# A change to a kernel

A Trainium2 kernel in raw Bass. Each change is traced through the code before it is run; then its result is given, and at the end why.

## The inputs

From the reference program:

~~~python
D_MODEL = 1024
BATCH = 1
SEQ = 256
DEPTH = 2
CHUNK = 64
EPS = 1e-6
N_A = DEPTH // 2
N_B = DEPTH - N_A
A_CHUNK = 128
A_DFF = 2 * D_MODEL
A_GROUPS = 8
A_GROUP_DIM = A_DFF // A_GROUPS
B_HEADS = 16
B_HEAD_DIM = D_MODEL // B_HEADS
N_LEFT_CHUNKS = 8
BAND = (N_LEFT_CHUNKS + 1) * CHUNK
MAX_REL = 256
ATTN_SCALE = B_HEAD_DIM ** -0.5
NEG_INF = -1e30
FFN_HIDDEN = -(-8 * D_MODEL // (3 * 256)) * 256
DEPTH_2 = 1
MEM_LEN = 256
HEAD_DIM = 64
NSA_HEADS = 8
NSA_KV_HEADS = 2
NSA_GROUP = NSA_HEADS // NSA_KV_HEADS
SB_HEADS = 8
MIX_WIDTH = (NSA_HEADS + SB_HEADS) * HEAD_DIM
CMP_LEN = 32
CMP_STRIDE = 16
CMP_HIDDEN = 256
SEL_BLOCK = 64
SEL_TOPK = 16
WINDOW = 512
Q_BLOCK = 128
ROT_DIM = HEAD_DIM // 4
ROPE_THETA = 500000.0
MEM_HEADS = 4
D_FF = 2816
NORM_EPS = 1e-6
NEG = -1e30
FORCE_SCORE = 1e4
KV_W = NSA_KV_HEADS * HEAD_DIM
IN_COLS = sum(IN_SPLITS)
_drawn_inputs = setup_inputs
def setup_inputs(seed=0):
    out = dict(first_inputs(seed))
    for name, value in second_inputs(seed + 1).items():
        if name != "x":
            out[name + "_2"] = value
    return out
def setup_inputs(seed=0):
    import zlib
    import numpy as np
    out = dict(_drawn_inputs(seed))
    spreads = {}
    factors = {'a_sgu_norm': 5.47,
     'kv_norm': 8.0,
     'b_norm': 8.0,
     'b_rel_bias': 5.303,
     'ffn_norm': 2.988,
     'nsa_q_norm_2': 8.0,
     'nsa_kc_norm_2': 8.0,
     'nsa_ks_norm_2': 8.0,
     'nsa_kw_norm_2': 8.0,
     'cmp_pos_k_2': 8.0,
     'cmp_pos_v_2': 3.128,
     'mem_x_norm_2': 8.0,
     'mem_kv_norm_2': 8.0,
     'mem_q_norm_2': 8.0,
     'mem_k_norm_2': 8.0,
     'ffn2_norm_2': 3.257}
    for name, (base, spread) in spreads.items():
        noise = np.random.default_rng([zlib.crc32(name.encode()), seed]).standard_normal(out[name].shape)
        drawn = base * np.exp(spread * noise) if base else spread * noise
        out[name] = __import__('jax').numpy.asarray(drawn.astype(out[name].dtype))
    for name, factor in factors.items():
        out[name] = (out[name] * factor).astype(out[name].dtype)
    return out
~~~

## The kernel

This version passes the check below. Parts that the changes do not touch are left out, as marked.

~~~python
import itertools
from contextlib import ExitStack
import concourse.bass as bass
import numpy as np
from concourse import mybir
ACT = mybir.ActivationFunctionType
ALU = mybir.AluOpType
AX = mybir.AxisListType
F32 = mybir.dt.float32
F32R = mybir.dt.float32r
I32 = mybir.dt.int32
D = 1024
# ... lines 13 to 30 left out
    def inc(self, name, *key, by=1):
        sem = self.sem(name)
        if self.counting:
            assert self.owner.setdefault(name, self.engine) is self.engine, name
            self.count[name] = self.count.get(name, 0) + by
            assert (name, key) not in self.value, (name, key)
            self.value[name, key] = self.count[name]
        return sem, by
# ... lines 39 to 44 left out
    def at(self, name, *key):
        return self.sem(name), 0 if self.counting else self.value[name, key]
# ... lines 47 to 96 left out
def flat(a):
    return a[:, :, :].rearrange("p a b -> p (a b)")
def half_of(parts, t):
    return [a[:, :, 128 * t:128 * t + 128] for a in parts]
def block(nc, io, out):
    ctx = ExitStack()
    sig = Signals(lambda name: ctx.enter_context(nc.semaphore(name)))
    at, inc, landed, also = sig.at, sig.inc, sig.landed, sig.also
    base = 16512
    K = 1024
# ... lines 107 to 114 left out
    xT = (mem("xThi", [128, 8, 256], F32R, o + 8 * K), mem("xTlo", [128, 8, 256], F32R, o + 16 * K))
# ... lines 116 to 126 left out
    PS = [ctx.enter_context(nc.psum_tensor(f"ps{i}", [128, 512], F32)) for i in range(8)]
    GB, XB, DB = (0, 1), (2, 3), ((4, 5), (6, 7))
    MB = ((1, 5), (6, 7))
    gain = lambda i: gains[:, 8 * i:8 * i + 8]
    columns, widths = {}, [0]
    def stat(*key, n=1):
        if key not in columns:
            columns[key] = widths[0]
            widths[0] += n
            assert widths[0] <= 608
        return stats[:, columns[key]:columns[key] + n]
# ... lines 138 to 195 left out
    kmT = put("kmT", [128, 2, 256])
# ... lines 197 to 243 left out
    mq = [put(f"q{t}", [128, 4, 64]) for t in range(2)]
    mqT = put("qT", [128, 2, 256])
    msb = [put(f"sb{i}", [128, 4, 256]) for i in range(2)]
    mPT = [put(f"PT{i}", [128, 4, 128]) for i in range(2)]
# ... lines 248 to 250 left out
    def tensor(e):
        nth = itertools.count()
        take = lambda: next(nth)
# ... lines 254 to 257 left out
        def turn(bank, srcs, *key):
            for i, s in enumerate(srcs):
                m = e.transpose(PS[bank][:, 128 * i:128 * i + 128], s, ident[:, :])
            m.then_inc(*inc("turned", *key))
        def turn_x(S, t, h, bank):
            turn(bank, [x[t][:, 512 * h + 128 * i:512 * h + 128 * i + 128] for i in range(4)], "x", S, t, h)
# ... lines 264 to 266 left out
        def project(key, bank, parts, pair, cols=512, kts=range(8), normed=None, last=False, ends=(0, 7)):
# ... lines 268 to 284 left out
        def project_T(key, bank, parts, pair, first, done=()):
# ... lines 286 to 297 left out
        def down_bank(h, bank, parts, us, kts, first, last, fresh=False):
# ... lines 299 to 313 left out
        def ahead(steps, n):
            for _ in range(n):
                next(steps, None)
        def finish(steps):
            for _ in steps:
                pass
        def enter(S, before, tail, first, spare=DB[0]):
# ... lines 321 to 412 left out
        def ffn(k, S, before, tail, hook=None, enter=enter):
# ... lines 414 to 462 left out
        def attention(tail):
# ... lines 464 to 503 left out
            wo = []
# ... lines 505 to 508 left out
            def scores(g):
                e.wait_ge(*at("akT", g))
                e.wait_ge(*at("aqT", g))
                for i in range(0, 4, 2):
                    for part in range(2):
                        for j in (i, i + 1):
                            if part == 0:
                                if g and j < 3:
                                    e.wait_ge(*at("attr", g - 1, j))
                            p = slice(64 * (j % 2), 64 * (j % 2) + 64)
                            ps = PS[S_banks[j]]
                            q, k = a_qT[g % 2][p, j // 2, :], a_kT[g % 2][p, j // 2, :]
                            if part == 0:
                                e.matmul(ps[:, 0:256], q[:, 128:256], k, start=True, stop=True)
                            else:
                                e.matmul(ps[:, 256:384], q[:, 0:128], k[:, 0:128], start=True, stop=True).then_inc(*inc("product", "as", g, j))
            def mix(g):
                def turn_p(j):
                    e.wait_ge(*at("apn", g, j))
                    if j > 1 or g:
                        e.wait_ge(*(at(f"apt{j % 2}", g, j - 2) if j > 1 else at(f"apt{j % 2}", g - 1, j + 2)))
                    turn(XB[j % 2], [a_s[j][:, 128 * i:128 * i + 128] for i in range(3)], "ap", g, j)
# ... lines 531 to 562 left out
        def mem_keys():
            banks = XB[1], GB[0]
# ... lines 565 to 580 left out
        def mixer(tail):
# ... lines 582 to 608 left out
            def turn_h1(n):
# ... lines 610 to 613 left out
                m.then_inc(*inc("turned", "h1", n))
# ... lines 615 to 652 left out
            def nsa_turn(f, j):
# ... lines 654 to 662 left out
                m.then_inc(*inc("turned", "n1", f, j))
            def stick_sums(f):
                for j in range(2):
# ... lines 666 to 668 left out
                    e.wait_ge(*(at("zsum", f - 1, j) if f else at("zm", 3, j)))
# ... lines 670 to 673 left out
            def nsa_mix(f):
# ... lines 675 to 684 left out
                e.wait_ge(*(at("olo", f - 1) if f else at("SV", 0)))
# ... lines 686 to 729 left out
            e.transpose(PS[1][:, 0:30], kraw[:, :, :].rearrange("p a b -> p (a b)"), ident[0:30, 0:30]).then_inc(*inc("turned", "key"))
# ... lines 731 to 737 left out
            wo = {}
            def out_steps(t, h, fs, first, last, fresh=False, done=()):
                for which, parts in ((0, oT), (1, oS)):
                    lhs = [a[:, :, 128 * t:128 * t + 128] for a in parts]
                    m = down_bank(h, MB[t][h], lhs, [wo.get(2 * which + i) for i in range(2)], fs, first and which == 0, last and which == 1, fresh)
                    if which == 0:
                        yield
                if last:
                    m.then_inc(*inc("product", "sum", "m", t, h))
                    used(*done)
                elif done:
                    m.then_inc(*inc("product", "used", done[0]))
                    used(*done[1:])
# ... lines 751 to 772 left out
            nsa_scores(3, 1)
            nsa_turn(2, 1)
            wo.update({i: take() for i in (0, 2)})
            finish(out_steps(0, 0, [0], True, False, True))
            stick_sums(3)
            nsa_mix(2)
            nsa_turn(3, 0)
            e.wait_ge(*at("olo", 1))
            finish(out_steps(0, 0, [1], False, False))
            stick_mix(2)
            nsa_turn(3, 1)
            finish(out_steps(0, 1, [0, 1], True, False))
# ... lines 785 to 804 stand in the diff
                e.wait_ge(*at("mqe", t))
# ... lines 806 to 822 stand in the diff
                    for i in range(2):
                        for j in range(2):
# ... lines 825 to 861 stand in the diff
                yield
                e.wait_ge(*at("molo", 1))
                for h in range(2):
                    m = down_bank(h, DB[1][h], half_of(moT, 1), wo, range(2), True, True)
                    m.then_inc(*inc("product", "sum", "c", 1, h))
                used(*wo)
            return tail()
# ... lines 869 to 877 stand in the diff
            for h in range(2):
                e.wait_ge(*at("res", before, 1, h))
                turn_x(S, 1, h, DB[0][h])
            first(range(4, 8))
        tail = gmlp()
        tail = ffn(0, "f0", "g", tail)
        tail = attention(tail)
# ... lines 885 to 891 stand in the diff
        nth = itertools.count()
        def split_part(i, p):
            cs = parts_of(i)[p]
            e.wait_ge(*at(raw_name(i, p), i))
            dst = unsplit[slot_of[i]] if i in whole else slots[slot_of[i]][0]
            e.activation(dst[:, cs], raw_cols(i, cs), ACT.Copy).then_inc(*inc("whi", i, p))
        def split(n=1):
            for _ in range(n):
                i = next(nth)
                if i == 27:
                    e.wait_ge(*at("product", "mix", 3, 1))
                elif i == 76:
                    e.wait_ge(*at("product", "aq", 3))
                elif i == 163:
                    e.wait_ge(*at("product", "smix", 3))
                elif i == 168:
                    e.wait_ge(*at("product", "sum", "m", 1, 1))
                elif slot_before[i] is not None:
                    e.wait_ge(*at("product", "used", slot_before[i]))
                for p in range(len(parts_of(i))):
                    split_part(i, p)
        def scaled_hi(S, t, h, parts=xT):
            e.wait_ge(*at("xmul", S, t, h))
            e.activation(parts[0][:, 4 * h:4 * h + 4, 128 * t:128 * t + 128], tmp[h][:, :, :], ACT.Copy).then_inc(*inc("xhi", S, t, h))
        def square_sum(S, t, src, cols=D):
            e.activation(junk[:, 0:cols], src, ACT.Square, accum_out=stat("ss", S, t)).then_inc(*inc("ssq", S, t))
        def squares(name, key, dst, src):
            e.activation(dst, src, ACT.Square).then_inc(*inc("sq", name, *key))
        def copy(dst, src, name, *key, scale=1.0):
            e.activation(dst, src, ACT.Copy, scale=scale).then_inc(*inc(name, *key))
        def enter(S, before):
            for h in range(2):
                scaled_hi(S, 0, h)
            e.wait_ge(*at("res", before, 0, 1))
            square_sum(S, 0, x[0][:, :])
            for h in range(2):
                scaled_hi(S, 1, h)
        def enter_second(S, before):
            e.wait_ge(*at("res", before, 1, 1))
            e.wait_ge(*at("ssq", S, 0))
            square_sum(S, 1, x[1][:, :])
        def gmlp():
            e.wait_ge(*at("pool", "mhalf"))
            e.activation(stat("first use"), stat("mhalf"), ACT.Gelu)
# ... lines 936 to 952 left out
            for c in range(4):
                for t in range(2):
                    e.wait_ge(*at("product", "v", c, t))
                    if c == 0:
                        e.wait_ge(*at("pool", "rstd", "g", t))
                    else:
                        e.wait_ge(*at("vlo", c - 1, t))
                    e.activation(ub[t][:, :], PS[GB[t]][:, :], ACT.Gelu, scale=stat("r", "g", t)).then_inc(*inc("gelu", "v", c, t))
# ... lines 961 to 966 left out
                    e.activation(junk[:, 0:512], ub[t][:, :], ACT.Square, accum_out=stat("vss", c, t)).then_inc(*inc("vsq", c, t))
# ... lines 968 to 971 left out
            def u_gelu(c, t):
                e.wait_ge(*at("product", "u", c, t))
                e.wait_ge(*(at("turned", "uv", c - 1, t) if c else at("vlo", 3, t)))
                e.activation(ub[t][:, :], PS[GB[t]][:, :], ACT.Gelu, scale=stat("r", "g", t)).then_inc(*inc("gelu", "u", c, t))
            def hi(c, t):
                e.wait_ge(*at("turned", "uv", c, t))
                if c > 1:
                    e.wait_ge(*at("product", "down", "g", c - 1, t))
                elif c == 1:
                    e.wait_ge(*at("product", "down", "g", 0, t))
                copy(flat(uvT[t][0]), PS[XB[1]][:, :], "uvhi", c, t)
# ... lines 983 to 991 left out
        def ffn(S, at_chunk, second):
            def gated(c, t):
                e.wait_ge(*at("product", "gu", S, c, t))
                if c == 0:
                    e.wait_ge(*at("pool", "rstd", S, t))
                else:
                    e.wait_ge(*at("hid", S, c - 1, t))
                e.activation(sil[t][:, :], PS[GB[t]][:, 0:256], ACT.Silu, scale=stat("r", S, t)).then_inc(*inc("silu", S, c, t))
            def hi(c, t):
                e.wait_ge(*at("turned", "hid", S, c, t))
                if c:
                    e.wait_ge(*at("product", "down", S, c - 1, t))
                copy(flat(hT[t][0]), PS[XB[t]][:, 0:256], "hidhi", S, c, t)
# ... lines 1005 to 1015 left out
        def attention():
# ... lines 1017 to 1019 left out
            def keep_v(g, t):
                e.wait_ge(*at("product", "av", g, t))
                if g == 0:
                    e.wait_ge(*at("pool", "rstd", "a", t))
# ... lines 1024 to 1033 left out
            def exps(g):
                nm, sm = stat("anm", g, n=8), stat("asm", g, n=8)
                for i in (0, 2):
                    e.wait_ge(*at("anm", g, i))
                    for j in (i, i + 1):
                        for c, cs in enumerate((slice(0, 256), slice(256, 384))):
                            k = 2 * j + c
                            m = e.activation(a_s[j][:, cs], a_s[j][:, cs], ACT.Exp, bias=nm[:, k:k + 1], accum_out=sm[:, k:k + 1])
                    m.then_inc(*inc("aexp", g, i))
            def turned_p(g, j):
                e.wait_ge(*at("turned", "ap", g, j))
                copy(flat(a_pT[1]), PS[XB[1]][:, 0:384], "apt1", g, j)
# ... lines 1046 to 1057 left out
        def mem_keys():
# ... lines 1059 to 1064 left out
            for t in range(2):
                e.wait_ge(*at("product", "mkv", t))
                e.wait_ge(*at("pool", "rstd", "mem", t))
# ... lines 1068 to 1074 left out
        def mixer():
# ... lines 1076 to 1081 left out
            for t in range(2):
                e.wait_ge(*at("pool", "rstd", "m", t))
                keep(t, E1[t][:, :], 512, "E1")
                e.wait_ge(*at("E1", t))
                e.wait_ge(*at("xlo", "m", 1, t))
                copy(tmp[t][:, :, :].rearrange("p a (b d) -> p a b d", b=2),
                     E1[t][:, 0:256].rearrange("p (a d) -> p a d", a=4).unsqueeze(2).to_broadcast([128, 4, 2, 64]), "twice", t)
            for t in range(2):
                split()
                e.wait_ge(*at("turned", "c", t))
# ... lines 1092 to 1099 left out
            def hidden(n, bank):
                e.wait_ge(*at("product", "h1", n))
                if n:
                    e.wait_ge(*at("turned", "h1", 0))
                copy(H1[:, :], PS[bank][:, 0:256], "H1", n)
            def hidden_gelu(n):
                e.wait_ge(*at("turned", "h1", n))
                e.activation(flat(H1T), PS[2][:, 0:60], ACT.Gelu_apprx_tanh).then_inc(*inc("H1T", n))
            def turned_qk(t):
                cs = slice(128 * t, 128 * t + 128)
                e.wait_ge(*at("turned", "q", t))
                copy(qnT[:, :, cs], PS[2][:, :].rearrange("p (a b) -> p a b", a=4), "qnT", t, scale=0.125)
                e.wait_ge(*at("turned", "k", t))
# ... lines 1113 to 1121 left out
            e.wait_ge(*at("turned", "rms", "m", 1))
# ... lines 1123 to 1139 left out
            for f in range(4):
                e.wait_ge(*at("zm", f, 1))
                e.activation(flat(L[f]), flat(ZM[f]), ACT.Softplus).then_inc(*inc("softplus", f))
            for t in range(2):
                e.activation(G[:, t, :], E2[t][:, 256:280], ACT.Exp, scale=-1.0).then_inc(*inc("gexp", t))
            def exps(f, j):
                nm, sm = stat("nnm", f, j, n=6), stat("nsm", f, j, n=6)
                e.wait_ge(*at("nnm", f, j))
                for n, (cs, *_) in enumerate(pieces):
                    m = e.activation(nsb[j][:, cs], nsb[j][:, cs], ACT.Exp, bias=nm[:, n:n + 1], accum_out=sm[:, n:n + 1])
                m.then_inc(*inc("nexp", f, j))
            def turned_p(f, j):
                d = nPT[j]
                if f:
                    e.wait_ge(*at("product", "nmix", f - 1))
                e.wait_ge(*at("turned", "n0", f, j))
                e.activation(d[:, 0:512], PS[2][:, :], ACT.Copy)
                e.wait_ge(*at("turned", "n1", f, j))
                e.activation(d[:, 512:768], PS[3][:, 0:256], ACT.Copy)
                if f == 0:
                    e.wait_ge(*at("pool", "nPT rows", j))
                copy(d[0:30, 768:1024], PS[3][0:30, 256:512], "npt", f, j)
            def stick_weights(f):
                e.wait_ge(*at("zsum", f, 1))
                e.activation(flat(L[f]), flat(ZM[f]), ACT.Exp).then_inc(*inc("A", f))
# ... lines 1165 to 1167 left out
            def outs(f):
                e.wait_ge(*at("product", "smix", f))
                for i, parts in enumerate((oT, oS)):
                    m = e.activation(parts[0][:, f, :], PS[0][:, 256 * i:256 * i + 256], ACT.Copy)
                m.then_inc(*inc("ohi", f))
            exps(0, 0)
            exps(0, 1)
            keep_sv(0)
            split()
            turned_p(0, 0)
            stick_weights(0)
            exps(1, 0)
            turned_p(0, 1)
            exps(1, 1)
            split()
            turned_p(1, 0)
            split()
            keep_sv(1)
            exps(2, 0)
            outs(0)
            turned_p(1, 1)
            exps(2, 1)
            stick_weights(1)
            turned_p(2, 0)
            outs(1)
            exps(3, 0)
            turned_p(2, 1)
            exps(3, 1)
            stick_weights(2)
            turned_p(3, 0)
            split()
            outs(2)
            turned_p(3, 1)
            stick_weights(3)
            outs(3)
            split()
        def to_mem():
            def queries(t):
                e.wait_ge(*at("product", "mq", t))
                e.wait_ge(*at("pool", "rstd", "c", t))
                copy(mq[t][:, :, :].rearrange("p h d -> p (h d)"), PS[0][:, 0:256], "mqe", t, scale=stat("r", "c", t))
                e.wait_ge(*at("mqe", t))
                squares("mq", (t,), junk[:, 0:256].rearrange("p (h d) -> p h d", h=4), mq[t][:, :, :])
# ... lines 1211 to 1256 stand in the diff
            split()
            for h in range(2):
                scaled_hi("f3", 1, h)
        def chunks(early, counts, beside=None):
            def at_chunk(c, start):
                if start:
                    split(early)
                    return
                if beside:
                    beside(c)
                split(counts[c])
            return at_chunk
# ... lines 1269 to 1275 left out
        def white(t):
            e.wait_ge(*at("res", "f1", t, 1))
# ... lines 1278 to 1282 left out
        for h in range(2):
            scaled_hi("f2", 0, h)
        white(0)
        for h in range(2):
            scaled_hi("f2", 1, h)
# ... lines 1288 to 1298 left out
        mixer()
        to_mem()
        ffn("f3", chunks(1, [3, 4, *[3] * 7, 1, 0]), lambda: enter_second("f3", "c"))
    def vector(e):
        nth = itertools.count()
        def split_part(i, p):
            hi, lo = slots[slot_of[i]]
            cs = parts_of(i)[p]
            e.wait_ge(*at("whi", i, p))
            e.tensor_tensor(lo[:, cs], raw_cols(i, cs), hi[:, cs].bitcast(F32), ALU.subtract).then_inc(*inc("wlo", i, p))
            if p == len(parts_of(i)) - 1:
                also("wlo", i)
        def split(n=1):
            for _ in range(n):
                i = next(nth)
                if i not in whole:
                    for p in range(len(parts_of(i))):
                        split_part(i, p)
        def scale(S, t, h, bank, g):
            if S == "aq":
                e.wait_ge(*(at("xlo", "aq", 0, h) if t else at("xlo", "a", 1, h)))
            else:
                e.wait_ge(*at("turned", "x", S, t, h))
            if S == "g" and t:
                e.wait_ge(*at("xlo", "g", 0, h))
            e.tensor_tensor(tmp[h][:, :, :], PS[bank][:, :].rearrange("p (k n) -> p k n", k=4),
                            g[:, 4 * h:4 * h + 4].unsqueeze(2).to_broadcast([128, 4, 128]), ALU.mult).then_inc(*inc("xmul", S, t, h))
        def scaled_lo(S, t, h, parts):
            hi, lo = (a[:, 4 * h:4 * h + 4, 128 * t:128 * t + 128] for a in parts)
            e.wait_ge(*at("xhi", S, t, h))
            e.tensor_tensor(lo, tmp[h][:, :, :], hi.bitcast(F32), ALU.subtract).then_inc(*inc("xlo", S, t, h))
        def scaled(S, t, banks, g, parts=xT):
            for h in range(2):
                scale(S, t, h, banks[h], g)
            for h in range(2):
                scaled_lo(S, t, h, parts)
        def residual(S, t, h, bank, factor=1.0):
            xs = x[t][:, 512 * h:512 * h + 512]
            e.wait_ge(*at("product", "sum", S, t, h))
            if factor == 1.0:
                m = e.tensor_tensor(xs, PS[bank][:, :], xs, ALU.add)
            else:
                m = e.scalar_tensor_tensor(out=xs, in0=PS[bank][:, :], scalar=factor, in1=xs, op0=ALU.mult, op1=ALU.add)
            m.then_inc(*inc("res", S, t, h))
        def enter(S, before, banks, g, factor=1.0, spare=DB[0], late=None, whiten=None):
            for h in range(2):
                residual(before, 0, h, banks[0][h], factor)
            for h in range(2):
                scale(S, 0, h, XB[h], g)
                scaled_lo(S, 0, h, xT)
            if late:
                late()
            for h in range(2):
                residual(before, 1, h, banks[1][h], factor)
            if whiten:
                whiten(0)
            scaled(S, 1, spare, g)
        def evac_lo(dst, ps, hi, name, *key):
            e.wait_ge(*at(hi, *key))
            e.tensor_tensor(dst[1], ps, dst[0].bitcast(F32), ALU.subtract).then_inc(*inc(name, *key))
        def gmlp():
            e.wait_ge(*at("gains"))
            u0, u1 = next(nth), next(nth)
            scale("g", 0, 0, XB[0], gain(0))
            split_part(u0, 0)
            scaled_lo("g", 0, 0, xT)
            split_part(u0, 1)
            split_part(u1, 0)
            scale("g", 1, 0, DB[0][0], gain(0))
            split_part(u1, 1)
            scaled_lo("g", 1, 0, xT)
# ... lines 1370 to 1374 left out
            for c in range(4):
                for t in range(2):
                    hi, lo = (a[:, 512 * c:512 * c + 512] for a in vparts[t])
                    e.wait_ge(*at("vhi", c, t))
                    e.tensor_tensor(lo, ub[t][:, :], hi.bitcast(F32), ALU.subtract).then_inc(*inc("vlo", c, t))
                    if c == 3:
                        e.wait_ge(*at("pool", "vrstd", t))
                        e.wait_ge(*at("vsq", 3, t))
                        e.tensor_scalar(junk[:, :], flat(ws), stat("vr", t), None, op0=ALU.mult).then_inc(*inc("wsm", t))
                        e.wait_ge(*at("wshi", t))
                        hi, lo = (flat(a) for a in wsp[t])
                        e.tensor_tensor(lo, junk[:, :], hi.bitcast(F32), ALU.subtract).then_inc(*inc("wslo", t))
                split((3, 2, 2, 1)[c])
            def gate(c, t):
                m = flat(tmp[t])
                e.wait_ge(*at("product", "mix", c, t))
                if t == 0:
                    e.wait_ge(*at(f"gs{c % 2}", c))
                e.tensor_tensor(m, PS[XB[0]][:, :], gs[c % 2][:, :], ALU.mult).then_inc(*inc("spm", c, t))
# ... lines 1394 to 1401 left out
            def lo(c, t):
                evac_lo([flat(a) for a in uvT[t]], PS[XB[1]][:, :], "uvhi", "uvlo", c, t)
# ... lines 1404 to 1414 left out
        def ffn(S, at_chunk):
            def gated(c, t):
                e.wait_ge(*at("silu", S, c, t))
                e.scalar_tensor_tensor(out=hid[t][:, :], in0=PS[GB[t]][:, 256:512], scalar=stat("r", S, t), in1=sil[t][:, :], op0=ALU.mult, op1=ALU.mult).then_inc(*inc("hid", S, c, t))
            def lo(c, t):
                evac_lo([flat(a) for a in hT[t]], PS[XB[t]][:, 0:256], "hidhi", "hidlo", S, c, t)
# ... lines 1421 to 1430 left out
        def rms_rows(S):
            for t in range(2):
                e.wait_ge(*at("pool", "rstd", S, t))
                if t == 0:
                    e.wait_ge(*at("ssq", S, 1))
                e.tensor_copy(junk[:, 128 * t:128 * t + 128], stat("r", S, t).to_broadcast([128, 128])).then_inc(*inc("rrow", S, t))
        def rms_out(S, rb, rb8):
            for t in range(2):
                cs = slice(128 * t, 128 * t + 128)
                e.wait_ge(*at("turned", "rms", S, t))
                e.tensor_copy(rb[:, cs], PS[6 + t][:, 0:128]).then_inc(*inc("rb", S, t))
                e.wait_ge(*at("rb", S, t))
                e.tensor_scalar(rb8[:, cs], rb[:, cs], 0.125, None, op0=ALU.mult).then_inc(*inc("rb8", S, t))
        def attention():
# ... lines 1445 to 1452 left out
            def keys(g, what):
                dst, scale = (a_kT, a_rb) if what == "k" else (a_qT, a_rb8)
# ... lines 1455 to 1457 left out
                e.tensor_tensor(dst[g % 2][:, :, :], PS[GB[what == "q"]][:, :].rearrange("p (a b) -> p a b", a=2),
                                scale[:, :].unsqueeze(1).to_broadcast([128, 2, 256]), ALU.mult).then_inc(*inc(f"a{what}T", g))
            cols = ((slice(0, 256), slice(0, 256)), (slice(256, 384), slice(0, 128)))
            def scores(g):
                nm = stat("anm", g, n=8)
                for i in (0, 2):
                    mx = stat("amx", g, i, n=4)
                    for j in (i, i + 1):
                        e.wait_ge(*at("product", "as", g, j))
                        if j == 0:
                            e.wait_ge(*at("pool", "abm", g))
                        for c, (cs, bs) in enumerate(cols):
                            k = 2 * (j - i) + c
                            m = e.tensor_tensor_reduce(a_s[j][:, cs], PS[(4, 5, 6, XB[1])[j]][:, cs], a_b[g % 2][:, j, bs][:, ::-1], 1.0, -3.0e38, ALU.add, ALU.max, mx[:, k:k + 1])
                        m.then_inc(*inc("attr", g, j))
                    e.wait_ge(*at("attr", g, i + 1))
                    e.tensor_scalar(nm[:, 2 * i:2 * i + 4], mx, -1.0, None, op0=ALU.mult).then_inc(*inc("anm", g, i))
                    if g == 1 and i == 0:
                        split()
            def weights(g):
                sm, rc = stat("asm", g, n=8), stat("arc", g, n=8)
                for i in (0, 2):
                    e.wait_ge(*at("aexp", g, i))
                    e.reciprocal(rc[:, 2 * i:2 * i + 4], sm[:, 2 * i:2 * i + 4]).then_inc(*inc("arc", g, i))
                    e.wait_ge(*at("arc", g, i))
                    for j in (i, i + 1):
                        for c, (cs, _) in enumerate(cols):
                            m = e.tensor_scalar(a_s[j][:, cs], a_s[j][:, cs], rc[:, 2 * j + c:2 * j + c + 1], None, op0=ALU.mult)
                        m.then_inc(*inc("apn", g, j))
            def turned_p(g, j):
                e.wait_ge(*at("turned", "ap", g, j))
                e.tensor_copy(flat(a_pT[0]), PS[XB[0]][:, 0:384]).then_inc(*inc("apt0", g, j))
# ... lines 1490 to 1531 left out
        def square_sums(name, key, n, rows=128, scratch=None):
            e.wait_ge(*at("sq", name, *key))
            e.tensor_reduce(stat("ss", name, *key, n=n)[0:rows], scratch, AX.X, ALU.add).then_inc(*inc("ss", name, *key))
        def head_norm(name, key, a, n, g, rows=128):
            r = stat("r", name, *key, n=n)[0:rows]
            e.wait_ge(*at("pool", "rstd", name, *key))
            e.tensor_tensor(a, a, r.unsqueeze(2).to_broadcast([rows, n, 64]), ALU.mult).then_inc(*inc("normed", name, *key))
            e.wait_ge(*at("normed", name, *key))
            return e.tensor_tensor(a, a, g, ALU.mult)
        def rope(name, key, a, n, cs, w, rows=128):
# ... lines 1542 to 1544 left out
            e.tensor_tensor(w[:, :, 8:16], a[:, :, 0:8], cs[:, 24:32].unsqueeze(1).to_broadcast(sh), ALU.mult).then_inc(*inc("crossed", name, *key))
            e.wait_ge(*at("crossed", name, *key))
            e.tensor_tensor(a[:, :, 0:16], a[:, :, 0:16], cs[:, 0:16].unsqueeze(1).to_broadcast([rows, n, 16]), ALU.mult).then_inc(*inc("turnd", name, *key))
            e.wait_ge(*at("turnd", name, *key))
            return e.tensor_tensor(a[:, :, 0:16], a[:, :, 0:16], w, ALU.add)
        def mem_keys():
            banks = XB[1], GB[0]
# ... lines 1552 to 1554 left out
            for t in range(2):
# ... lines 1556 to 1559 left out
                head_norm("mk", (t,), k, 4, gmk[:, :].unsqueeze(1).to_broadcast([128, 4, 64])).then_inc(*inc("mkn", t))
            yield
            for t in range(2):
                e.wait_ge(*at("turned", "km", t))
                e.tensor_copy(kmT[:, :, 128 * t:128 * t + 128], PS[banks[t]][:, 0:256].rearrange("p (a b) -> p a b", a=2)).then_inc(*inc("kmT", t))
            yield
        def whiten(t):
            if t == 0:
                e.wait_ge(*at("gfin"))
            e.wait_ge(*at("turned", "x", "f2", t, 1))
            e.wait_ge(*at("pool", "rstd", "fin", t))
            e.scalar_tensor_tensor(out=x[t][:, :], in0=x[t][:, :], scalar=stat("r", "fin", t), in1=gfin[:, :], op0=ALU.mult, op1=ALU.mult).then_inc(*inc("white", t))
        def mixer():
# ... lines 1573 to 1588 left out
            def norm_qk(t):
# ... lines 1590 to 1595 left out
                e.wait_ge(*at("turned", "c", t))
                w = tmp[t][:, 0:2, :].rearrange("p a b -> p (a b)")[:, 0:192].rearrange("p (h d) -> p h d", h=12)
                rope("qk", (t,), a, 12, cs_[:, t, :], w).then_inc(*inc("QKr", t))
            def stick_T(what, i):
                dst, scale = (sT[0], rb8) if what == "q" else (sT[1], rb)
# ... lines 1601 to 1603 left out
                e.tensor_tensor(dst[:, 2 * i:2 * i + 2, :], PS[GB[i]][:, :].rearrange("p (a b) -> p a b", a=2),
                                scale[:, :].unsqueeze(1).to_broadcast([128, 2, 256]), ALU.mult).then_inc(*inc("sT" + what, i))
            def stick_z(f, banks):
                for j in range(2):
# ... lines 1608 to 1610 left out
                    e.tensor_tensor(ZM[f][:, j, :], PS[banks[j]][:, 0:384], flat(strict), ALU.add).then_inc(*inc("zm", f, j))
# ... lines 1612 to 1633 left out
            head_norm("kc", (), a, 1, gkc[:, :].unsqueeze(1), 30).then_inc(*inc("gained", "kc"))
# ... lines 1635 to 1638 left out
            e.wait_ge(*at("turned", "key"))
# ... lines 1640 to 1646 left out
            def gates():
                for t in range(2):
# ... lines 1649 to 1652 left out
                    e.reciprocal(g, g).then_inc(*inc("gate", t))
            def nsa_max(f, j):
                mx, nm = stat("nmx", f, j, n=6), stat("nnm", f, j, n=6)
                e.wait_ge(*at("product", "ns", f, j))
                if f:
                    e.wait_ge(*at("turned", "n1", f - 1, j))
# ... lines 1659 to 1663 left out
                e.tensor_scalar(nm, mx, -1.0, 1e29, op0=ALU.mult, op1=ALU.min).then_inc(*inc("nnm", f, j))
            def nsa_weights(f, j):
                sm, rc = stat("nsm", f, j, n=6), stat("nrc", f, j, n=6)
                e.wait_ge(*at("nexp", f, j))
                e.tensor_scalar(sm, sm, 1e-30, None, op0=ALU.max).then_inc(*inc("nw1", f, j))
                e.wait_ge(*at("nw1", f, j))
                e.reciprocal(rc, sm).then_inc(*inc("nw2", f, j))
# ... lines 1671 to 1674 left out
                e.tensor_tensor(rv, rv, G[:, :, 12 * j + 3 * f:12 * j + 3 * f + 3], ALU.mult).then_inc(*inc("nw3", f, j))
                e.wait_ge(*at("nw3", f, j))
                for n, (cs, *_) in enumerate(pieces):
                    m = e.tensor_scalar(nsb[j][:, cs], nsb[j][:, cs], rc[:, n:n + 1], None, op0=ALU.mult)
                m.then_inc(*inc("nw", f, j))
            def outs(f):
                e.wait_ge(*at("ohi", f))
                for i, parts in enumerate((oT, oS)):
                    m = e.tensor_tensor(parts[1][:, f, :], PS[0][:, 256 * i:256 * i + 256], parts[0][:, f, :].bitcast(F32), ALU.subtract)
                m.then_inc(*inc("olo", f))
            def sums(f):
                for j in range(2):
                    e.wait_ge(*at("product", "ss", f, j))
                    e.tensor_tensor(ZM[f][:, j, :], ZM[f][:, j, :], PS[6 + j][:, 0:384], ALU.subtract).then_inc(*inc("zsum", f, j))
# ... lines 1689 to 1706 left out
            outs(0)
            nsa_max(3, 0)
            nsa_weights(2, 1)
            sums(2)
            outs(1)
            nsa_max(3, 1)
            nsa_weights(3, 0)
            sums(3)
            nsa_weights(3, 1)
            split()
            outs(2)
            split()
# ... lines 1719 to 1768 stand in the diff
                if start:
                    split(early)
                    return
                if beside:
                    beside(c)
                split(counts[c])
            return at_chunk
        gmlp()
        enter("f0", "g", DB, gain(3), late=split)
        ffn("f0", chunks(1, [3, 4, *[3] * 8, 1]))
        attention()
        enter("f1", "a", ((0, 1), (4, 5)), gain(4), spare=DB[1])
        ffn("f1", chunks(2, [3, 4, *[3] * 8, 1]))
        gg = stat("gg", n=8)
        e.tensor_tensor(gg, gain(10), gain(5), ALU.mult).then_inc(*inc("gg"))
        e.wait_ge(*at("gg"))
        enter("f2", "f1", DB, gg, whiten=whiten)
# ... lines 1786 to 1800 left out
        mixer()
        to_mem()
        ffn("f3", chunks(2, [3, 4, *[3] * 7, 1, 0]))
        for t in range(2):
            for h in range(2):
                residual("f3", t, h, DB[t][h], 0.5)
    def gpsimd(e):
# ... lines 1808 to 1810 left out
        def rstd(S, *key, n=1, rows=128, width=1024, of="ssq", r="r"):
# ... lines 1812 to 1815 left out
            done(e.tensor_tensor(to, m, h.to_broadcast([rows, n]) if n > 1 else h, ALU.pow), "rstd" if r == "r" else r, S, *key)
# ... lines 1817 to 1882 left out
        e.wait_ge(*at("turned", "k", 1))
# ... lines 1884 to 1889 left out
    def sync(e):
# ... lines 1891 to 1902 left out
        def load_gs(c):
            if c > 1:
                e.wait_ge(*at("spm", c - 2, 1))
            e.dma_start(gs[c % 2][:, :], io["g_sgu"][512 * c:512 * c + 512].unsqueeze(0).to_broadcast([128, 512])).then_inc(*landed(f"gs{c % 2}", c))
        def load_bias(g):
            e.wait_ge(*(at("attr", g - 2, 3) if g > 1 else at("res", "g", 1, 1)))
# ... lines 1909 to 1936 left out
        e.wait_ge(*at("res", "a", 1, 1))
# ... lines 1938 to 1940 left out
        for t in range(2):
            e.dma_start(pos[:, t:t + 1], p[128 * t:128 * t + 128].unsqueeze(1), allow_slow_non_contiguous=True).then_inc(*landed("pos", t))
# ... lines 1943 to 1953 left out
        e.wait_ge(*at("kmT", 1))
        e.dma_start(flat(gQK), row("qk_norm")).then_inc(*landed("gqk"))
# ... lines 1956 to 1961 left out
        for t in range(2):
            for h in range(2):
                cs = slice(512 * h, 512 * h + 512)
                e.wait_ge(*at("res", "f3", t, h))
# ... lines 1966 to 1970 left out
        sig.engine = program
# ... lines 1972 to 2014 left out
    for n, lo, hi in (("Q", 0, 512), ("A", 512, 1024), ("B", 1024, 1304), ("sq", 1304, 1816), ("sk", 1816, 2328), ("sv", 2328, 2840)):
# ... lines 2016 to 2044 left out
~~~

## The check

Each version is built for the chip and then run in the instruction-level simulator with its race detector on. The run must end, and the outputs must be finite and agree with the reference within bounds. A version can fail by a data race, a semaphore race, a deadlock, NaN or inf, wrong values, a read of memory that it has not written, or a refusal by the build. The simulator fills memory that was never written with NaN and refuses most reads of bytes that still belong to an earlier tile.

## Change 1, to the kernel above

~~~diff
--- before.py
+++ after.py
@@ -785,20 +785,30 @@
             nsa_mix(3)
             stick_mix(3)
             wo.update({i: take() for i in (1, 3)})
+            def second(i, h):
+                if i == 0:
+                    e.wait_ge(*at("zsum", 3, h))
+                yield from out_steps(1, h, range(2 * i, 2 * i + 2), i == 0, i == 1, done=(wo[i], wo[2 + i]) if h else ())
+            def turn_c(h):
+                e.wait_ge(*at("res", "m", 0, h))
+                turn_x("c", 0, h, XB[h])
+            y = second(0, 0)
+            ahead(y, 1)
             finish(out_steps(0, 0, [2], False, False, True))
+            finish(y)
+            finish(second(0, 1))
+            e.wait_ge(*at("olo", 3))
+            finish(out_steps(0, 0, [3], False, True))
             finish(out_steps(0, 1, [2], False, False))
-            e.wait_ge(*at("olo", 3))
-            for h in range(2):
-                finish(out_steps(0, h, [3], False, True))
-            def rest():
-                for i, fs in enumerate((range(0, 2), range(2, 4))):
-                    for h in range(2):
-                        if i == 0:
-                            e.wait_ge(*at("zsum", 3, h))
-                        yield from out_steps(1, h, fs, i == 0, i == 1, done=(wo[i], wo[2 + i]) if h else ())
-                        yield
-            return rest()
-        def to_mem(rest):
+            turn_c(0)
+            finish(out_steps(0, 1, [3], False, True))
+            y = second(1, 0)
+            ahead(y, 1)
+            turn_c(1)
+            finish(y)
+            finish(second(1, 1))
+        def to_mem():
+            wq = [take()]
             def queries(t):
                 project(("mq", t), 0, half_of(xT, t), wq, cols=256, normed=("c", t), last=t)
             def turn_q(t):
@@ -806,17 +816,17 @@
                 if t:
                     e.wait_ge(*at("mqT", 0))
                 turn(1, [mq[t][:, 2 * i:2 * i + 2, :].rearrange("p h d -> p (h d)") for i in range(2)], "mq", t)
-            def scores(t, banks):
+            def scores(t, f, banks):
                 e.wait_ge(*at("mqT", t))
-                for j in range(4):
-                    p = slice(64 * (j % 2), 64 * (j % 2) + 64)
-                    m = e.matmul(PS[banks[j % 2]][:, 256 * (j // 2):256 * (j // 2) + 256], mqT[p, j // 2, 128 * t:128 * t + 128], kmT[p, j // 2, :], start=True, stop=True)
-                    if j >= 2:
-                        m.then_inc(*inc("product", "ms", t, j - 2))
-            def turn_p(t, banks):
-                for f in range(2):
-                    e.wait_ge(*at("mw", t, f))
-                    turn(banks[f], [msb[t][:, 2 * f + i // 2, 128 * (i % 2):128 * (i % 2) + 128] for i in range(4)], "mp", t, f)
+                for j in range(2):
+                    p = slice(64 * j, 64 * j + 64)
+                    m = e.matmul(PS[banks[j]][:, 256 * f:256 * f + 256], mqT[p, f, 128 * t:128 * t + 128], kmT[p, f, :], start=True, stop=True)
+                m.then_inc(*inc("product", "ms", t, f))
+            def turn_p(t, f, banks):
+                if f == 0:
+                    e.wait_ge(*at("mexp", t, 1))
+                e.wait_ge(*at("mw", t, f))
+                turn(banks[f], [msb[t][:, 2 * f + i // 2, 128 * (i % 2):128 * (i % 2) + 128] for i in range(4)], "mp", t, f)
             def mix(t, bank):
                 for f in range(2):
                     e.wait_ge(*at("mpt", t, f))
@@ -825,37 +835,29 @@
                             h = 2 * f + j
                             m = e.matmul(PS[bank][64 * j:64 * j + 64, 128 * f:128 * f + 128], vm[i][:, 64 * h:64 * h + 64], mPT[f][:, 2 * j + i, :], start=i == 0, stop=i == 1)
                     m.then_inc(*inc("product", "mmix", t, f))
-            ahead(rest, 2)
-            for h in range(2):
-                e.wait_ge(*at("res", "m", 0, h))
-                turn_x("c", 0, h, XB[h])
-            ahead(rest, 2)
-            wq = [take()]
             queries(0)
-            ahead(rest, 1)
-            turn_q(0)
-            ahead(rest, 1)
-            scores(0, XB)
-            ahead(rest, 1)
-            for h in range(2):
-                if h:
-                    ahead(rest, 1)
+            for h in range(2):
                 e.wait_ge(*at("res", "m", 1, h))
                 turn_x("c", 1, h, DB[0][h])
+            turn_q(0)
+            scores(0, 0, XB)
+            scores(0, 1, XB)
             e.wait_ge(*at("mqe", 0))
             queries(1)
-            turn_p(0, XB)
+            turn_p(0, 0, XB)
             turn_q(1)
+            turn_p(0, 1, XB)
+            scores(1, 0, DB[1])
             mix(0, 4)
+            scores(1, 1, DB[1])
             wo = [take()]
-            e.wait_ge(*at("res", "m", 1, 1))
-            scores(1, DB[1])
             e.wait_ge(*at("molo", 0))
             e.wait_ge(*at("mpt", 0, 1))
             for h in range(2):
                 down_bank(h, XB[h], half_of(moT, 0), wo, range(2), True, True, fresh=h == 0).then_inc(*inc("product", "sum", "c", 0, h))
             def tail():
-                turn_p(1, DB[1])
+                turn_p(1, 0, DB[1])
+                turn_p(1, 1, DB[1])
                 yield
                 e.wait_ge(*at("mqT", 1))
                 mix(1, 1)
@@ -869,9 +871,8 @@
         def enter_last(S, before, tail, first):
             for h in range(2):
                 e.wait_ge(*at("res", before, 0, h))
-            for h in range(2):
                 turn_x(S, 0, h, XB[h])
-            ahead(tail, 2)
+                ahead(tail, 1)
             first(range(0, 2))
             finish(tail)
             first(range(2, 4))
@@ -885,7 +886,8 @@
         tail = ffn(1, "f1", "a", tail, enter=lambda *a: enter(*a, spare=DB[1]))
         keys = mem_keys()
         tail = ffn(2, "f2", "f1", tail, lambda c: next(keys) if c in (2, 3, 4, 6) else None)
-        tail = to_mem(mixer(tail))
+        mixer(tail)
+        tail = to_mem()
         tail = ffn(3, "f3", "c", tail, enter=enter_last)
         finish(tail)
     def scalar(e):
@@ -1211,46 +1213,48 @@
             def turned_q(t):
                 e.wait_ge(*at("turned", "mq", t))
                 copy(mqT[:, :, 128 * t:128 * t + 128], PS[1][:, 0:256].rearrange("p (a b) -> p a b", a=2), "mqT", t, scale=0.125)
-            def exps(t, banks):
+            def exps(t, f, banks):
                 nm, sm, r = stat("mnm", t, n=4), stat("msm", t, n=4), stat("r", "mq", t, n=4)
-                e.wait_ge(*at("mnm", t))
-                for j in range(4):
+                e.wait_ge(*at("mnm", t, f))
+                for j in range(2 * f, 2 * f + 2):
                     m = e.activation(msb[t][:, j, :], PS[banks[j % 2]][:, 256 * (j // 2):256 * (j // 2) + 256], ACT.Exp,
                                      bias=nm[:, j:j + 1], scale=r[:, j:j + 1], accum_out=sm[:, j:j + 1])
-                m.then_inc(*inc("mexp", t))
-            def turned_p(t, banks):
-                for f in range(2):
-                    e.wait_ge(*at("turned", "mp", t, f))
-                    if t:
-                        e.wait_ge(*at("product", "mmix", 0, f))
-                    copy(flat(mPT[f]), PS[banks[f]][:, :], "mpt", t, f)
+                m.then_inc(*inc("mexp", t, f))
+            def turned_p(t, f, banks):
+                e.wait_ge(*at("turned", "mp", t, f))
+                if t:
+                    e.wait_ge(*at("product", "mmix", 0, f))
+                copy(flat(mPT[f]), PS[banks[f]][:, :], "mpt", t, f)
             def hi(t, bank):
                 e.wait_ge(*at("product", "mmix", t, 1))
                 copy(half_of(moT, t)[0], PS[bank][:, 0:256].rearrange("p (a b) -> p a b", a=2), "mohi", t)
+            split(2)
             for h in range(2):
                 scaled_hi("c", 0, h)
             e.wait_ge(*at("res", "m", 0, 1))
             square_sum("c", 0, x[0][:, :])
             split()
             queries(0)
+            scaled_hi("c", 1, 0)
             turned_q(0)
-            split()
-            exps(0, XB)
-            for h in range(2):
-                scaled_hi("c", 1, h)
+            scaled_hi("c", 1, 1)
             e.wait_ge(*at("ss", "mq", 0))
             e.wait_ge(*at("res", "m", 1, 1))
             square_sum("c", 1, x[1][:, :])
-            split()
+            exps(0, 0, XB)
+            exps(0, 1, XB)
             queries(1)
-            turned_p(0, XB)
+            turned_p(0, 0, XB)
             turned_q(1)
+            turned_p(0, 1, XB)
             hi(0, 4)
-            exps(1, DB[1])
-            turned_p(1, DB[1])
-            for h in range(2):
-                scaled_hi("f3", 0, h)
+            exps(1, 0, DB[1])
+            exps(1, 1, DB[1])
+            turned_p(1, 0, DB[1])
+            scaled_hi("f3", 0, 0)
+            turned_p(1, 1, DB[1])
             hi(1, 1)
+            scaled_hi("f3", 0, 1)
             e.wait_ge(*at("ss", "mq", 1))
             e.wait_ge(*at("res", "c", 0, 1))
             square_sum("f3", 0, x[0][:, :])
@@ -1719,50 +1723,61 @@
             outs(3)
             split()
         def to_mem():
-            def scores_max(t, banks):
-                mx, nm = stat("mmx", t, n=4), stat("mnm", t, n=4)
+            def scores_max(t, f, banks):
+                mx, nm = stat("mmx", t, f, n=2), stat("mnm", t, n=4)[:, 2 * f:2 * f + 2]
+                e.wait_ge(*at("product", "ms", t, f))
                 for i in range(2):
-                    e.wait_ge(*at("product", "ms", t, i))
-                    m = e.tensor_reduce(mx.rearrange("p (a b) -> p b a", b=2)[:, i, :], PS[banks[i]][:, :].rearrange("p (a b) -> p a b", a=2), AX.X, ALU.max, negate=True)
-                m.then_inc(*inc("mmx", t))
-                e.wait_ge(*at("mmx", t))
-                e.wait_ge(*at("pool", "rstd", "mq", t))
-                e.tensor_tensor(nm, mx, stat("r", "mq", t, n=4), ALU.mult).then_inc(*inc("mnm", t))
-            def weights(t):
+                    m = e.tensor_reduce(mx[:, i:i + 1], PS[banks[i]][:, 256 * f:256 * f + 256], AX.X, ALU.max, negate=True)
+                m.then_inc(*inc("mmx", t, f))
+                e.wait_ge(*at("mmx", t, f))
+                if f == 0:
+                    e.wait_ge(*at("pool", "rstd", "mq", t))
+                e.tensor_tensor(nm, mx, stat("r", "mq", t, n=4)[:, 2 * f:2 * f + 2], ALU.mult).then_inc(*inc("mnm", t, f))
+            def weights(t, f):
+                hs = slice(2 * f, 2 * f + 2)
                 sm, rc = stat("msm", t, n=4), stat("mrc", t, n=4)
-                e.wait_ge(*at("mexp", t))
-                e.reciprocal(rc, sm).then_inc(*inc("mrc", t))
-                e.wait_ge(*at("mrc", t))
-                for f in range(2):
-                    e.tensor_tensor(msb[t][:, 2 * f:2 * f + 2, :], msb[t][:, 2 * f:2 * f + 2, :], rc[:, 2 * f:2 * f + 2].unsqueeze(2).to_broadcast([128, 2, 256]), ALU.mult).then_inc(*inc("mw", t, f))
+                e.wait_ge(*at("mexp", t, f))
+                e.reciprocal(rc[:, hs], sm[:, hs]).then_inc(*inc("mrc", t, f))
+                e.wait_ge(*at("mrc", t, f))
+                e.tensor_tensor(msb[t][:, hs, :], msb[t][:, hs, :], rc[:, hs].unsqueeze(2).to_broadcast([128, 2, 256]), ALU.mult).then_inc(*inc("mw", t, f))
             def lo(t, bank):
                 evac_lo(half_of(moT, t), PS[bank][:, 0:256].rearrange("p (a b) -> p a b", a=2), "mohi", "molo", t)
             squares = junk[:, 0:256].rearrange("p (h d) -> p h d", h=4)
-            for h in range(2):
-                residual("m", 0, h, MB[0][h])
-            scaled("c", 0, XB, gain(7))
-            split()
+            residual("m", 0, 0, MB[0][0])
+            split()
+            residual("m", 0, 1, MB[0][1])
+            for h in range(2):
+                scale("c", 0, h, XB[h], gain(7))
+            residual("m", 1, 0, MB[1][0])
+            for h in range(2):
+                scaled_lo("c", 0, h, xT)
+            residual("m", 1, 1, MB[1][1])
+            split()
+            scale("c", 1, 0, DB[0][0], gain(7))
             square_sums("mq", (0,), 4, scratch=squares)
-            residual("m", 1, 0, MB[1][0])
-            scores_max(0, XB)
-            scale("c", 1, 0, DB[0][0], gain(7))
-            residual("m", 1, 1, MB[1][1])
-            scaled_lo("c", 1, 0, xT)
             scale("c", 1, 1, DB[0][1], gain(7))
-            scaled_lo("c", 1, 1, xT)
-            weights(0)
-            split()
+            for h in range(2):
+                scaled_lo("c", 1, h, xT)
+            for f in range(2):
+                scores_max(0, f, XB)
+            for f in range(2):
+                weights(0, f)
             square_sums("mq", (1,), 4, scratch=squares)
+            scores_max(1, 0, DB[1])
             lo(0, 4)
-            scores_max(1, DB[1])
-            for h in range(2):
-                residual("c", 0, h, XB[h])
-            weights(1)
-            scaled("f3", 0, XB, gain(9))
+            scores_max(1, 1, DB[1])
+            weights(1, 0)
+            residual("c", 0, 0, XB[0])
+            weights(1, 1)
+            scale("f3", 0, 0, XB[0], gain(9))
+            residual("c", 0, 1, XB[1])
+            scaled_lo("f3", 0, 0, xT)
+            scale("f3", 0, 1, XB[1], gain(9))
             lo(1, 1)
             split()
             for h in range(2):
                 residual("c", 1, h, DB[1][h])
+            scaled_lo("f3", 0, 1, xT)
             scaled("f3", 1, DB[0], gain(9))
         def chunks(early, counts, beside=None):
             def at_chunk(c, start):
~~~

### Trace

1. Hunks in diff order.
 - Tensor mixer tail: `rest()` becomes `second(i, h)` and `turn_c(h)`, run inline. It touches banks 1 and 5 (t=0), 6 and 7 (t=1), 2 and 3 (transposes of x), `product` and `turned`.
 - Tensor `to_mem`: `wq` is taken first; `scores` and `turn_p` are split by `f`; issue order changes. Banks 0, 1, 2, 3, 4, 6, 7.
 - `enter_last`: transposes and tail steps alternate.
 - Driver: `mixer(tail)` then `to_mem()`.
 - Scalar `to_mem`: `exps`, `turned_p` by `f`; `split(2)` moves to the front; `scaled_hi` calls are spread out.
 - Vector `to_mem`: `scores_max`, `weights` by `f`, with `mmx`, `mnm`, `mrc`, `mw` keyed `(t, f)`; residuals and `scaled_lo` reordered.

2. Mixer tail, banks. Does `second(0, 0)` overwrite bank 6 while the sums are still read? `e.wait_ge(*at("zsum", 3, h))` follows Vector's read of `PS[6 + j]`, and bank 7 gets the same wait for h=1. `ahead(y, 1)` leaves a group open in bank 6 while `out_steps(0, 0, [2], ...)` writes bank 1. The banks differ, so neither group's start clears the other's bits. Blocks f=0 and 1 have the earlier `at("olo", 1)`; f=3 and `second(1, ...)` follow `at("olo", 3)`. The fresh load of the second weight pair stays on the first use of that pair. The wait for `olo 2` appears as `at("olo", f - 1)` in `nsa_mix(3)`.

3. Mixer tail, deadlock. `turn_c(0)` needs `res m 0 0`, which Vector issues after `sum m 0 0`, and that sum is issued before `turn_c(0)`. `turn_c(1)` needs `res m 0 1`; Vector first runs one `split()`, which waits on Scalar's `split(2)`. Index 168, which waits on `sum m 1 1`, would close a cycle if it fell there. From the FFN shape (33 pieces, 11 chunks) and the trailing counts, Scalar's four `to_mem` splits are about 162 to 165, so 168 falls inside `f3`. Index 163 waits on `smix 3`, already issued. The slot tables are left out; four mixer output weights are live together, so with slots taken in rotation the two pieces of `split(2)` likely follow the first two of them, released by `second(0, 1)`. No cycle is shown.

4. `queries(0)` on bank 0. The last reader is Vector's `outs(3)`, covered by `olo 3`. Scalar's `queries(0)` squares into `junk` after `pool rstd c 0`, which follows the square sum. This closes.

5. `scores(0, f, XB)`. The new body writes, for f=0, `PS[2][:, 0:256]` then `PS[3][:, 0:256]`, and increments `ms 0 0` on the second. The next issued call is `scores(0, 1, XB)`, which writes `PS[2][:, 256:512]` and `PS[3][:, 256:512]`. Its only wait is `at("mqT", t)`, already met. Vector's `scores_max(0, 0, XB)` waits `at("product", "ms", t, f)` = `ms 0 0`, then reduces `PS[2][:, 0:256]` and `PS[3][:, 0:256]`. Is anything ordering that read with the f=1 matmuls? Nothing on Tensor waits for `mmx` or `mnm` between the two calls, and Vector waits only for `ms 0 0`. So Tensor may write bank 2 or 3 on all 128 partitions while Vector reads the same bank.

6. Do disjoint columns save it? The Trainium skill's PSUM page says a TensorE write against a VectorE read in one bank and one 32-partition quadrant collides, disjoint columns included, and that the hardware does not arbitrate. The removed code incremented only at `j >= 2`, the last write into each bank, so a bank was complete before Vector read it. That protection went with the split.

7. Scalar against Vector in the same banks. `exps(0, 0, XB)` waits `at("mnm", t, f)` = `mnm 0 0`, then reads `PS[2][:, 0:256]` and `PS[3][:, 0:256]`. Vector's next work after `mnm 0 0` is `scores_max(0, 1, XB)`, which reads `PS[2][:, 256:512]` and `PS[3][:, 256:512]`. No wait separates them. The same page counts ScalarE-read with VectorE-read as a collision. In the old body `mnm` came after both reductions had read both banks, so `exps` started with Vector clear of them. This second conflict is likely in real time too, since both engines are released by the same event.

8. t=1. `scores(1, 0, DB[1])` writes banks 6 and 7, then `mix(0, 4)`, then `scores(1, 1, DB[1])` writes them again. Vector's `scores_max(1, 0, DB[1])` needs only `ms 1 0`. The waits inside `mix(0, 4)` are on `mpt` of t=0, whose copies on Scalar wait for no t=1 maximum, so they do not order Vector's read before the f=1 write. The pattern repeats.

9. `turn_p(0, 0, XB)` rewrites bank 2 after `mexp 0 1`, which follows all exponentials and both reductions. Bank 3 is covered by the same earlier wait on Tensor. That place is sound.

10. Vector tail and `tmp`. `scale("c", 1, h)` overwrites `tmp[h]`; `turned x c 1 h` follows `queries(0)`, a call of `project`, whose body is left out but which consumes the low parts. At the end, `scaled_lo("f3", 0, 1, xT)` reads `tmp[1]` after both `residual("c", 1, h, ...)`, and `scaled("f3", 1, ...)` writes `tmp[1]` again. The wait `turned x f3 1 1` comes from `res c 1 1`, now issued before that read. `first(range(2, 4))` touches only the h=0 half of the K tiles. So the old ordering through the residual is lost here; the explicit `at("xlo", "g", 0, h)` in `scale` shows where such an overwrite has a wait. Whether one queue's own read then write counts is less certain than steps 5 and 7.

11. Operands. `mnm` sliced to two columns, `mmx` with n=2, and the reciprocal of `sm[:, hs]` match in shape, and `msm` columns are written by `exps(t, f)` before `mexp t f`. Each reduction reads one PSUM input. The stats width grows by nothing: two pairs replace one group of four.

12. Weighing. The first fault met is in `to_mem`: unordered accesses of banks 2 and 3 by Tensor and Vector, then by Scalar and Vector, repeated on 6 and 7. The `tmp[1]` overwrite comes later. Values would otherwise be right and no cycle shows. The forecast is a race report on PSUM banks.

Verdict before the run: it fails with a data race (chance of passing: 13 in 100).

### Result

The version failed with a data race.

~~~text
PsumBankConflict: PSUM bank conflict (core 0): DVE READ(ps2) and the earlier PE WRITE(ps2) both use PSUM bank 2, partitions 0-31, and nothing orders them: the earlier instruction is PE instruction #4882 and engine DVE is only synchronized with PE instructions through #4881.
Prior Instruction I-5931 :  PE Matmult wait:S[mqT]>=1 out=[dt.float32@ps2_set+256:[[512, 128], [1, 256]]] in=[dt.float32@m_kmT_140_set+256:[[512, 64], [1, 256]], dt.float32@y_qT_197_set+256:[[512, 64], [1, 128]]] start_tensor_calc=True stop_tensor_calc=True tile_size=(64, 128) tile_position=(0, 0) 
Current Instruction I-10153 : DVE TensorReduce wait:S[product]>=322 out=[dt.float32@stats_80_set+474:[[608, 128], [1, 1]]] in=[dt.float32@ps2_set:[[512, 128], [1, 256]]] op=AluOpType.max axis=AxisListType.X negate=True 
~~~

## Trying a fix

Step 5 found it: the earlier write is the f=1 matmul at `ps2_set+256`, PE #4882, while DVE's reduction of `ps2_set` waited only for `product` >= 322, PE #4881. The patch makes both phases end in a bank pair before its next reader starts. Step 10's lost `tmp[1]` ordering is mended as well.

~~~diff
--- before.py
+++ after.py
@@ -1216,5 +1216,5 @@
             def exps(t, f, banks):
                 nm, sm, r = stat("mnm", t, n=4), stat("msm", t, n=4), stat("r", "mq", t, n=4)
-                e.wait_ge(*at("mnm", t, f))
+                e.wait_ge(*at("mnm", t, 1))
                 for j in range(2 * f, 2 * f + 2):
                     m = e.activation(msb[t][:, j, :], PS[banks[j % 2]][:, 256 * (j // 2):256 * (j // 2) + 256], ACT.Exp,
@@ -1324,6 +1324,6 @@
             else:
                 e.wait_ge(*at("turned", "x", S, t, h))
-            if S == "g" and t:
-                e.wait_ge(*at("xlo", "g", 0, h))
+            if S in ("g", "f3") and t:
+                e.wait_ge(*at("xlo", S, 0, h))
             e.tensor_tensor(tmp[h][:, :, :], PS[bank][:, :].rearrange("p (k n) -> p k n", k=4),
                             g[:, 4 * h:4 * h + 4].unsqueeze(2).to_broadcast([128, 4, 128]), ALU.mult).then_inc(*inc("xmul", S, t, h))
@@ -1726,5 +1726,5 @@
             def scores_max(t, f, banks):
                 mx, nm = stat("mmx", t, f, n=2), stat("mnm", t, n=4)[:, 2 * f:2 * f + 2]
-                e.wait_ge(*at("product", "ms", t, f))
+                e.wait_ge(*at("product", "ms", t, 1))
                 for i in range(2):
                     m = e.tensor_reduce(mx[:, i:i + 1], PS[banks[i]][:, 256 * f:256 * f + 256], AX.X, ALU.max, negate=True)
~~~

Tensor finishes all four score blocks before Vector reduces, and Vector finishes both reductions before Scalar reads; `turn_p` already waits for `mexp t 1`. `scores(1, 1, DB[1])` follows `mix(0, 4)`, which needs `mpt` but no t=1 maximum, so no cycle arises. The `xlo` wait names an earlier Vector instruction. No space is added. The remaining risk is an ordering or slot fault in left-out lines that the first report hid. Chance of passing: 77 in 100.

The patched version passed the check.

The run confirms that the checker accepts the patched version, which was not run on a chip. The two changed waits cure the bank fault. They give up the overlap of the f=0 reductions with the f=1 matmuls, at t=1 also with `mix(0, 4)`, and that of the f=0 exponentials with the f=1 reductions; `weights` and `turn_p` stay split by `f`. No run tested the `xlo` hunk alone, so its need is not proven.

## Why change 1 failed

The rule that decides the case is the PSUM page's: two engines in one bank and 32-partition quadrant need an order, disjoint columns included. Before the change, Vector's waits covered the last write into each bank, and the single `mnm` came after both reductions.

A chip would be harmed when the accesses overlap: the page reports `PSUM_COLLISION`, status 1004, and wrong data for colliding reads.

The trace in hindsight. The forecast was right. Step 5 decided it, naming the banks, the columns and the missing order; step 6 supplied the rule and what had protected the old code.

One list is incomplete: step 1 leaves bank 5 out of the banks of Tensor `to_mem`, though `turn_x("c", 1, h, DB[0][h])` writes banks 4 and 5. The verdict does not rest on it. Step 3 rests on left-out slot tables and an estimate, "about 162 to 165".

Steps 7 and 8 name further pairs of the same kind, which the failing run did not report; the patched version orders them by the same two waits. Step 10's `tmp[1]` overwrite was not reported either. The patched version makes `scale` wait for `xlo f3 0 h`. Whether the checker would have objected without that wait is not settled by these runs.

To carry over. When a wait that covered a whole PSUM bank is split so that a consumer starts on half its columns, check that no other engine can still write or read the other half of that bank. Disjoint columns give no protection; a different bank or quadrant, or a wait, does.
